# A change to a kernel

A Trainium2 kernel in Tile. Each change is traced through the code before it is run; then its result is given, and at the end why.

## The inputs

From the reference program:

~~~python
D_MODEL = 1024
BATCH = 1
SEQ = 1024
DEPTH = 1
CHUNK = 64
PLE_DIM = 256
N_MIXERS = 3
LN_EPS = 1e-5
DEEPNORM_ALPHA = (2 * DEPTH) ** 0.25
DEEPNORM_BETA = (8 * DEPTH) ** -0.25
A_HEADS = 4
A_DK = D_MODEL // 8
A_DV = D_MODEL // 4
A_CONV = 4
B_HEADS = 4
B_DK = D_MODEL // 8
B_DV = D_MODEL // 4
B_RANK = 16
B_TAU = 16.0
C_EXPAND = 128
C_HEADS = D_MODEL // C_EXPAND
C_DV = D_MODEL // C_HEADS
N_EXPERTS = 16
N_GROUPS = 4
EXPERTS_PER_GROUP = N_EXPERTS // N_GROUPS
TOP_K = 2
D_EXPERT = D_MODEL // 2
N_A = (DEPTH + N_MIXERS - 1) // N_MIXERS
N_B = (DEPTH + N_MIXERS - 2) // N_MIXERS
N_C = DEPTH // N_MIXERS
A_PROJ = 2 * A_HEADS * A_DK + 2 * A_HEADS * A_DV + 2 * A_HEADS
B_PROJ = 2 * B_HEADS * B_DK + 2 * B_HEADS * B_DV + B_RANK
C_PROJ = 2 * C_HEADS * C_EXPAND + 2 * C_HEADS * C_DV
kernel_name = 'hybrid_mlstm_gla_hgrn2_moe_trunk'
~~~

The reference program's inputs, by name, type and shape:

~~~text
x: float32 [1, 1024, 1024]
p: float32 [1, 1, 1024, 256]
ln1_g: float32 [1, 1024]
ln1_b: float32 [1, 1024]
ln2_g: float32 [1, 1024]
ln2_b: float32 [1, 1024]
mlstm_w_in: float32 [1, 1024, 3080]
mlstm_conv: float32 [1, 4, 1024]
mlstm_gate_b: float32 [1, 8]
mlstm_norm_g: float32 [1, 1024]
mlstm_w_out: float32 [1, 1024, 1024]
gla_w_in: float32 [0, 1024, 3088]
gla_w_a2: float32 [0, 16, 512]
gla_b_a: float32 [0, 512]
gla_norm_g: float32 [0, 1024]
gla_w_out: float32 [0, 1024, 1024]
hgrn_w_in: float32 [0, 1024, 4096]
hgrn_lb: float32 [1, 1024]
hgrn_norm_g: float32 [0, 1024]
hgrn_w_out: float32 [0, 1024, 1024]
router_w: float32 [1024, 16]
router_b: float32 [16]
exp_w_gate: float32 [1, 16, 1024, 512]
exp_w_up: float32 [1, 16, 1024, 512]
exp_w_down: float32 [1, 16, 512, 1024]
ple_w_proj: float32 [1, 256, 1024]
ple_w_gate: float32 [1, 1024, 1024]
~~~

## The kernel

This version passes the check below. Parts that the changes do not touch are left out, as marked.

~~~python
import math
from contextlib import ExitStack
from functools import partial
import numpy as np
import concourse.bacc as bacc
import concourse.bass as bass
import concourse.tile as tile
from concourse import mybir
from concourse.bass_utils import run_bass_kernel_spmd
F32 = mybir.dt.float32
F32R = mybir.dt.float32r
BF = mybir.dt.bfloat16
# ... lines 13 to 16 left out
PSUM = bass.MemoryType.PSUM
DRAM = bass.MemoryType.DRAM
T = 1024
D = 1024
NT = T // 128
ND = D // 128
H = 4
DK = 128
DV = 256
NE = 16
DE = 512
NF = DE // 128
PLE = 256
EPS = 1e-5
ALPHA = 2.0 ** 0.25
KSCALE = DK ** -0.5
BIG = 1.0e38
NMINI = 8
OVER = 128 * NE + 64 * NMINI
NOVER = 16
ORDER = [r for p in zip(range(NMINI), range(NMINI, NE)) for r in p] + list(range(NE - NMINI, NMINI))
POOL_SHARE = 4
POOL_PHASE = 0
# ... lines 40 to 48 stand in the diff
PR = 300
PR1 = 200
ZB = 4
IAT = 1
TH = 1
TV = 1
ADG = 1
ZG = (1, 2, 3, 4, 5, 6, 7)
HS, HV, HG = 1024, 1024, 1024
NB = dict(xg=2, xt=2, ht=2, yo=2, e=2)
def trunk(ctx, tc, io, out):
    nc = tc.nc
    V, S, G, PE, SP = nc.vector, nc.scalar, nc.gpsimd, nc.tensor, nc.sync
    def pool(name, bufs=1, **kw):
        return tc.tile_pool(name=name, bufs=bufs, **kw)
    def f32(ap):
        return ap.bitcast(F32)
    CONV = [None]
    MM = []
    def split(hi, lo, src, eng=None):
        n = src.shape[-1]
        part = lambda a, i, w: a[..., i:i + w] if w < n else a
        eng = eng or V
        wh = HS if n == 2048 else n
        wl = (HV if eng is V else HG) if n == 2048 else n
        for i in range(0, n, wh):
            CONV[0] = S.activation(part(hi, i, wh), part(src, i, wh), AF.Copy)
        for i in range(0, n, wl):
            ins = eng.tensor_tensor(part(lo, i, wl), part(src, i, wl), part(f32(hi), i, wl), op=ALU.subtract)
        return ins
    def product(ps, terms, start=True, stop=True):
        n = len(terms)
        for i, (a, b) in enumerate(terms):
            ins = PE.matmul(ps, a, b, start=start and i == 0, stop=stop and i == n - 1)
        MM.append(ins.ins)
    const = ctx.enter_context(pool("const"))
    dram = ctx.enter_context(tc.tile_pool(name="dram", bufs=1, space=DRAM))
# ... lines 86 to 88 left out
    x1_d = dram.tile([T, D], F32, name="x1_d")
# ... lines 90 to 92 left out
    identr = const.tile([128, 128], F32R, name="identr")
# ... lines 94 to 99 left out
    slot = rt.tile([128, 2, NT], I32, name="slot")
# ... lines 101 to 110 left out
    slots1 = rt.tile([128, 192], BF, name="slots1")
    tokid = rt.tile([128, NT, 2], BF, name="tokid")
    pcol = rt.tile([128, 1], F32, name="pcol")
    trb = rt.tile([128, 2, 128], BF, name="trb")
    rb = rt.tile([128, NE], F32, name="rb")
    LG = rt.tile([128, NT, NE], F32, name="LG")
# ... lines 117 to 120 left out
    AB = rt.tile([128, NE, NT], BF, name="AB")
    RS = rt.tile([128, NE, NT], BF, name="RS")
    def routing_constants(p):
        s192 = p.tile([128, 1056], F32, name="s192", tag="wr", bufs=3)[:, :192]
        tk0 = p.tile([128, 1056], F32, name="tk0", tag="wr", bufs=3)[:, :2 * NT].rearrange("p (c i) -> p c i", c=NT)
        S.dma_start(c16, io["c16"].to_broadcast([128, 3, NE]))
        S.dma_start(pcol, io["pcol"])
        S.dma_start(s192, io["s192"].to_broadcast([128, 192]))
        S.dma_start(tk0, io["tokid"])
        S.dma_start(rb, io["rb"].to_broadcast([128, NE]))
# ... lines 131 to 137 left out
    pw = ExitStack()
    with ExitStack() as pa:
        xpool = pa.enter_context(pool("xT"))
        wpool = pa.enter_context(pool("wA"))
        pmm = pa.enter_context(pool("pmm", bufs=3, space=PSUM))
        pr = ExitStack()
        rp = pr.enter_context(pool("rec", bufs=2, side="right"))
        psm = pr.enter_context(pool("psm", bufs=2, space=PSUM, side="right"))
        pnu = pr.enter_context(pool("pnu", bufs=2, space=PSUM, side="right"))
        puu = pr.enter_context(pool("puu", bufs=1, space=PSUM, side="right"))
# ... lines 148 to 150 left out
        XH = [xpool.tile([128, ND, 512], F32R, name=f"xh{i}") for i in range(2)]
        XL = [xpool.tile([128, ND, 512], F32R, name=f"xl{i}") for i in range(2)]
        def load_x(half, k2):
            raw = rp.tile([128, T], F32, name="xr", tag="qk", bufs=4)
# ... lines 155 to 157 left out
        def load_w(src, n):
            raw = wpool.tile([128, 1056], F32, name="wr", tag="wr", bufs=3)[:, :n]
            SP.dma_start(raw, src)
            hi = wpool.tile([128, 1056], F32R, name="wh", tag="wh", bufs=4)[:, :n]
            lo = wpool.tile([128, 1056], F32R, name="wl", tag="wl", bufs=4)[:, :n]
            split(hi, lo, raw)
            return hi, lo
        QK = {}
        def qk_units(*us, first=False):
# ... lines 167 to 171 left out
            for half in range(2):
                ps = {u: pmm.tile([128, 512], F32, name="mm") for u in us}
# ... lines 174 to 193 left out
        def vo_product(ps, w, t):
            half, o = divmod(t, 4)
            for k in range(ND):
                wh, wl = w[k // 4]
                xh = XH[half][:, k, 128 * o:128 * o + 128]
                xl = XL[half][:, k, 128 * o:128 * o + 128]
# ... lines 200 to 203 left out
        def v_unit(h):
            n = 264 if h == 0 else 256
            w = vo_weights(io["wv0"] if h == 0 else io["wv"][h - 1], n)
            for t in range(NT):
                ps = pmm.tile([128, 512], F32, name="mm")
# ... lines 209 to 219 left out
        def o_unit(h, w):
            for t in range(NT):
                ps = pmm.tile([128, 512], F32, name="mm")
                vo_product(ps[:, :256], w, t)
                sg = wpool.tile([128, 256], F32, name="sg", bufs=2)
# ... lines 225 to 230 left out
        def gates():
# ... lines 232 to 242 left out
            mm = rp.tile([H, 3, NT], F32, name="mrow", bufs=1)
            mx = rp.tile([H, NT + 1], F32, name="mst", bufs=1)
            V.memset(mx[:, 0:1], 0.0)
            pt = psm.tile([128, 128], F32, name="sm")
# ... lines 247 to 249 left out
            br = [pmm.tile([128, 512], F32, name="mm") for _ in range(2)]
# ... lines 251 to 262 left out
            wi = rp.tile([128, NT, 128], F32, name="wi", tag="wt", bufs=2)[:H]
# ... lines 264 to 286 left out
        def rec(h):
# ... lines 288 to 296 left out
            q, kk = QK[2 * h], QK[2 * h + 1]
            C = CH = CL = None
            small = lambda name: rp.tile([128, 128], F32R, name=name)
            for c in range(NT):
# ... lines 301 to 308 left out
                ph, pl = small("ph"), small("pl")
                split(ph, pl, P)
                vh, vl = VH[h, c], VL[h, c]
                nu = pnu.tile([128, 258], F32, name="nu")
                if c:
                    qs = rp.tile([128, 128], F32, name="qs")
                    G.tensor_tensor(qs, q[:, cs], wb[:, c], op=ALU.mult)
                    sh, sl = small("sh"), small("sl")
                    split(sh, sl, qs, G)
                    product(nu, [(sh, CH), (sh, CL), (sl, CH)], True, False)
                product(nu, [(ph, vh), (ph, vl), (pl, vh)], c == 0, True)
                nb = rp.tile([128, 256], F32, name="nb", bufs=3)
                S.activation(nb, nu[:, :256], AF.Copy)
                SP.dma_start(num_d[c, :, h], nb)
# ... lines 323 to 328 left out
                PE.transpose(kn, kk[:, cs], ident)
                uh, ul = small("uh"), small("ul")
                sc = wks[:, c, h:h + 1]
                S.activation(uh, kn, AF.Copy, scale=sc)
                V.scalar_tensor_tensor(ul, kn, sc, f32(uh), op0=ALU.mult, op1=ALU.subtract)
                U = puu.tile([128, 258], F32, name="U")
                product(U, [(uh, vh), (uh, vl), (ul, vh)])
# ... lines 336 to 343 left out
                split(CH, CL, C)
        S.dma_start(cm, io["cm"])
        S.dma_start(taps, io["taps"])
        S.dma_start(gbias, io["gbias"].to_broadcast([128, 2 * H]))
        S.dma_start(sel, io["sel"])
        V.tensor_copy(identr, ident)
# ... lines 350 to 352 left out
        V.memset(epsa, EPS / ALPHA ** 2)
# ... lines 354 to 358 left out
        for h in range(H):
            rec(h)
            if h == 1:
                zt = rp.tile([128, T], F32, name="zt", tag="mb", bufs=1)
                G.memset(zt, 0.0)
                for i in range(NOVER):
                    SP.dma_start(y_d[OVER + 128 * i:OVER + 128 * i + 128], zt)
# ... lines 366 to 373 left out
        pr.close()
        wo = pw.enter_context(pool("wout", side="right", reuse_waits="tile"))
        yp = pw.enter_context(pool("yp", side="right", reuse_waits="tile"))
        ptr = ctx.enter_context(pool("ptr2", bufs=3, space=PSUM, side="right", reuse_waits="tile"))
        pix = ctx.enter_context(pool("pix2", bufs=1, space=PSUM, side="right", reuse_waits="tile"))
        routing_constants(wpool)
        ng = wo.tile([128, ND], F32, name="ng")
        S.dma_start(ng, io["ng"])
        rr = wo.tile([128, ND, NE], F32, name="rr")
        lncol = wo.tile([128, 2, ND], F32, name="lncol")
        S.dma_start(rr, io["rw"])
        S.dma_start(lncol, io["lncol"])
# ... lines 386 to 388 left out
        V.tensor_tensor(rd, rd, flo, op=ALU.max)
        V.reciprocal(rd, rd)
        V.tensor_tensor(tmp, rd, rd, op=ALU.mult)
        V.tensor_tensor(tmp, tmp, ssq, op=ALU.mult)
        S.activation(tmp, tmp, AF.Sqrt, bias=epsc, scale=1.0 / DV)
        V.reciprocal(tmp, tmp)
        V.tensor_tensor(hs, rd, tmp, op=ALU.mult)
        WH, WL = [], []
        def load_wout(k):
            raw = wpool.tile([128, 1056], F32, name="wr", tag="wr", bufs=3)[:, :D]
            SP.dma_start(raw, io["wout"][:, k])
            wh = wo.tile([128, D], F32R, name=f"woh{k}")
            wl = wo.tile([128, D], F32R, name=f"wol{k}")
            S.activation(wh, raw, AF.Copy, scale=ng[:, k:k + 1])
            V.scalar_tensor_tensor(wl, raw, ng[:, k:k + 1], f32(wh), op0=ALU.mult, op1=ALU.subtract)
            WH.append(wh)
            WL.append(wl)
        o_unit(2, w2)
        for k in range(ND):
            if k == 2:
# ... lines 409 to 428 stand in the diff
            SP.dma_start(nm, num_d[t])
            SP.dma_start(sg, sig_d[t])
            for h in range(H):
                V.scalar_tensor_tensor(nm[:, h], nm[:, h], hs[:, h, t:t + 1], sg[:, h],
                                       op0=ALU.mult, op1=ALU.mult)
            yh = yp.tile([128, D], F32R, name="yh")
            yl = yp.tile([128, D], F32R, name="yl")
# ... lines 436 to 442 stand in the diff
        return rawp.tile([128, 2048], F32, name="wraw")
    pmm = ctx.enter_context(pool("pmm2", bufs=4, space=PSUM, reuse_waits="tile"))
    HOME = {}
    def mt(shape, dt, name, tag=None, **kw):
        return HOME[tag or name].tile(shape, dt, name=name, tag=tag or name, **{"bufs": 2, **kw})
    def home(p, names):
        HOME.update({n: p for n in names.split()})
    pieces = [0]
    PIECES = {}
    def new_piece(kind):
        p = PIECES[kind]
        p.append(p.pop(0))
        lo = p[-1].tile([128, 2048], F32R, name="wlo")
        return p[-1].tile([128, 2048], F32R, name="whi"), lo
    def split_piece(raw, shape, into, eng=None):
        hi, lo = new_piece(into) if isinstance(into, int) else into
        pieces[0] += 1
        split(hi, lo, raw, eng or (G if pieces[0] % 4 == 0 else V))
        a, b = shape
        return (hi.rearrange("p (a b) -> p a b", a=a), lo.rearrange("p (a b) -> p a b", a=a))
    QUEUE, clock = [], [0]
    def queue_piece(raw, shape, kind):
        hi, lo = new_piece(kind)
        pieces[0] += 1
        eng = G if pieces[0] % 4 == 0 else V
        left = [2]
        def chunk(c):
            S.activation(hi[:, c], raw[:, c], AF.Copy)
            eng.tensor_tensor(lo[:, c], raw[:, c], f32(hi)[:, c], op=ALU.subtract)
            left[0] -= 1
        for i in range(2):
            QUEUE.append(partial(chunk, slice(1024 * i, 1024 * i + 1024)))
        a, b = shape
        return (hi.rearrange("p (a b) -> p a b", a=a), lo.rearrange("p (a b) -> p a b", a=a), left)
# ... lines 477 to 484 left out
    def load_part(fetch, m, eng=None):
        res = []
        for half in range(2):
            shape = (4, 512) if m < 2 else (2, D)
            if fetch is None:
                res.append(split_piece(RAW[m, half], shape, m, eng and eng[half]))
            else:
                raw = new_raw()
                fetch(raw, m, half)
                res.append(queue_piece(raw, shape, m))
        return res
    def find_tokens(e, parts, nt=NT, p=None, pi=None):
        pi = pi or pix.tile([128, 512], F32, name="pi")
        new = p.tile if p else mt
        idx = [new([128, 1], I32, name="idx", bufs=3) for _ in parts]
        idf = new([128, 2, 2], F32, name="idf", bufs=1)
        for j, (a, b) in enumerate(parts):
            for c in range(nt):
                PE.matmul(pi[:b - a, 2 * j:2 * j + 2], e[:, c, a:b], tokid[:, c], start=c == 0, stop=c == nt - 1)
        for j, (a, b) in enumerate(parts):
            V.tensor_copy(idf[:b - a, j], pi[:b - a, 2 * j:2 * j + 2])
            V.tensor_tensor(idx[j][:b - a], idf[:b - a, j, 0:1], idf[:b - a, j, 1:2], op=ALU.add)
        return idx
    def gather_x(idx, n, rows=T):
        xg = mt([128, D], F32, name="xg")
        GATH[0] = G.indirect_dma_start(out=xg[:n], out_offset=None, in_=x1_d[:rows],
                                       in_offset=bass.IndirectOffsetOnAxis(ap=idx[:n, :1], axis=0))
        return xg, n
    def cut(xg, n):
        xh = mt([128, D], F32R, name="xh", bufs=1)
        xl = mt([128, D], F32R, name="xl", bufs=1)
        LAST[0] = split(xh[:n], xl[:n], xg[:n])
        return xh, xl
    def tr_full(res, hi, lo, nk, name):
        both = nk == NF and mt([128, 2, nk, 128], F32R, name=name)
        for i, src in enumerate((hi, lo)):
            dst = both[:, i] if both else mt([128, nk, 128], F32R, name=f"{name}{i}")
            res.append(dst)
            for q in range(nk // 4):
                pt = ptr.tile([128, 4, 128], F32R, name="tr")
                for k in range(4):
                    kk = 4 * q + k
                    PE.transpose(pt[:, k], src[:, 128 * kk:128 * kk + 128], identr)
                with tc.high_priority(offset=200):
                    if i == 0:
                        CONV[0] = S.activation(dst[:, 4 * q:4 * q + 4], f32(pt), AF.Copy)
                    else:
                        LAST[0] = V.tensor_copy(dst[:, 4 * q:4 * q + 4], f32(pt))
                yield
    def tr_mini(res, hi, lo, nk, name):
        dst = mt([128, nk, 128], F32R, name=name, bufs=1)
        res.append(dst)
        for q in range(nk // 4):
            pt = ptr.tile([128, 4, 128], F32R, name="tr")
            for k in range(4):
                kk = 4 * q + k
                for i, src in enumerate((hi, lo)):
# ... lines 542 to 547 left out
    def first_full(res, x, w):
        ps = pmm.tile([128, 512], F32, name="mm")
        res.append(ps)
        xh, xl = x
# ... lines 552 to 556 left out
    def first_mini(res, x, w, name):
        ps = pmm.tile([128, 512], F32, name="mm")
        for k in range(ND):
            wh, wl = use(w[k // 4])
            product(ps, [(x[0][:, k], wh[:, k % 4]), (x[0][:, k], wl[:, k % 4])], k == 0, k == ND - 1)
            if k == ND - 1:
                dst = mt([64, DE], F32, name=name, bufs=1)
# ... lines 564 to 566 left out
    def part(f, *a):
        res = []
        return res, f(res, *a)
    def run(chain, n=NT * NE, also=None, first=0, every=1):
        for i, _ in zip(range(n), chain):
            tick()
            if also and i >= first and (i - first) % every == 0:
                next(also, None)
        if also:
            for _ in also:
                pass
    def now(chain):
        for _ in chain:
            pass
# ... lines 581 to 584 left out
    def silu(g, n):
        sg = mt([128, DE], F32, name="sg", bufs=1)
# ... lines 587 to 591 left out
    def halves(sg, n):
        hb = mt([128, 2, DE], F32R, name="hh", bufs=1)
        hh, hl = hb[:, 0], hb[:, 1]
        split(hh[:n], hl[:n], sg[:n])
        return hh, hl
    def full_out(h, w, dst):
        hh, hl = h
        yo = mt([128, D], F32, name="yo")
        for n in range(2):
            ps = pmm.tile([128, 512], F32, name="mm")
            ns = slice(512 * n, 512 * n + 512)
            for k in range(NF):
                wh, wl = use(w[k // 2])
                product(ps, [(hh[:, k], wh[:, k % 2, ns]), (hh[:, k], wl[:, k % 2, ns]),
                             (hl[:, k], wh[:, k % 2, ns])], k == 0, k == NF - 1)
                if k == NF - 1:
                    S.activation(yo[:, ns], ps, AF.Copy)
                    if n:
                        dst(yo)
                yield
    def mini_out(h, w, dst):
        yo = mt([128, D], F32, name="yo")
        for n in range(2):
            ps = pmm.tile([128, 512], F32, name="mm")
            ns = slice(512 * n, 512 * n + 512)
            for k in range(NF):
                wh, wl = use(w[k // 2])
                product(ps, [(h[0][:, k], wh[:, k % 2, ns]), (h[0][:, k], wl[:, k % 2, ns])],
                        k == 0, k == NF - 1)
                if k == NF - 1:
                    fold(ps, yo[:64, ns])
                    if n:
                        dst(yo)
                yield
    LAST, GATH = [None], [None]
    FETCH, IDX, X, XM, WG, WU, WD, EM = ({} for _ in range(8))
    mini = lambda i: ORDER[i] < NMINI
    def fetcher(r):
        if r == 0:
            FETCH[0] = lambda raw, m, half: SP.dma_start(raw, W3[m][0, half])
            return
        ev = SP.value_load(rid[0:1, ORDER[r]:ORDER[r] + 1], min_val=0, max_val=NE - 1)
        def fetch(raw, m, half):
            SP.dma_start(raw, W3[m][bass.ds(ev, 1), half].rearrange("o p f -> (o p) f"))
        FETCH[r] = fetch
    def mark(r):
        width = 192 if mini(r) else 128
        v = val[:, ORDER[r]]
        e = mt([128, NT, 192], BF, name="e")
# ... lines 641 to 643 left out
    def locate(r):
        idx = find_tokens(EM[r], [(0, 128), (128, 192)] if mini(r) else [(0, 128)])
        X[r] = gather_x(idx[0], 128)
        if mini(r):
            XM[r] = gather_x(idx[1], 64)
    def cut_rows(r):
        X[r] = cut(*X[r])
    def cut_mini(r):
        XM[r] = cut(*XM[r])
    def turn(r):
        parts, X[r] = X[r], []
        return tr_full(X[r], *parts, ND, "xt")
    def turn_mini(r):
        parts, XM[r] = XM[r], []
        return tr_mini(XM[r], *parts, ND, "xm")
    def extra_piece(src, kind):
        raw = new_raw()
        SP.dma_start(raw, src)
        return queue_piece(raw, (2, D), kind)
    def embed(ts):
        for t in ts:
            if t % 2 == 0:
                pbuf = new_raw().rearrange("p (a d) -> p a d", a=2)
            PP.append(pbuf[:, t % 2])
            for n in range(2):
                ns = slice(512 * n, 512 * n + 512)
                ps = pmm.tile([128, 512], F32, name="mm")
                for k in range(2):
                    ts = slice(128 * t, 128 * t + 128)
                    product(ps, [(pxt[0][:, k, ts], pwt[0][:, k, ns]), (pxt[0][:, k, ts], pwt[1][:, k, ns]),
                                 (pxt[1][:, k, ts], pwt[0][:, k, ns])], k == 0, k == 1)
                S.activation(PP[t][:, ns], ps, AF.Copy)
    PP = []
    pm_, pe_ = ExitStack(), ExitStack()
    with ExitStack() as pb_:
        sp = pb_.enter_context(pool("outs", reuse_waits="tile"))
        op = pb_.enter_context(pool("outp", bufs=2, reuse_waits="tile"))
        RW = sp.tile([128, ND, 2, NE], F32R, name="RW", bufs=1)
        RZ = sp.tile([128, ND, 2, NE], F32R, name="RZ", bufs=1)
        st2 = sp.tile([32, NE], F32, name="st2", bufs=1)
        S.dma_start(st2, io["st2"])
        gr = sp.tile([128, 2, ND, NE], F32, name="gr", bufs=1)
        ones = sp.tile([128, 128], F32, name="ones", bufs=1)
        cs = sp.tile([128, 2, NE], F32, name="cs", bufs=1)
        V.memset(ones, 1.0)
        for i in range(2):
            V.tensor_tensor(gr[:, i], rr, lncol[:, i, :, None].to_broadcast([128, ND, NE]), op=ALU.mult)
        split(RW[:, :, 0], RW[:, :, 1], gr[:, 0])
        V.tensor_copy(RZ[:, :, 0], f32(RW[:, :, 0]))
        V.memset(f32(RZ[:, :, 1]), 0.0)
        V.tensor_reduce(cs, gr.rearrange("p a k e -> p a e k"), axis=AX.X, op=ALU.add)
        pc = pix.tile([128, 512], F32, name="pi")
# ... lines 696 to 716 stand in the diff
            V.reciprocal(mv[:, 2:3], mv[:, 2:3])
            V.scalar_tensor_tensor(mv[:, 3:4], mv[:, 0:1], -1.0, mv[:, 2:3], op0=ALU.mult, op1=ALU.mult)
# ... lines 719 to 728 stand in the diff
            else:
# ... lines 730 to 747 stand in the diff
            tmp_ = lambda *sh: sp.tile([128, *sh], F32, name=f"sel{len(tmps)}_{n}", bufs=1 if n > 1 else 2)
            tmps = []
            def new(*sh):
                t = tmp_(*sh)
                tmps.append(t)
                return t
            over = lambda a, k: a[:, :, None].to_broadcast([128, n, k])
            flat = lambda a: a.rearrange("p c g -> p (c g)")
            lg, sc = LG[:, c0:c1], SC[:, c0:c1]
            bm, sm, sl = new(n), new(n), new(n, NE)
            V.tensor_reduce(bm, lg, axis=AX.X, op=ALU.max)
            tt(sc, lg, over(bm, NE), op=ALU.subtract)
            S.activation(sc, sc, AF.Exp)
            V.tensor_reduce(sm, sc, axis=AX.X, op=ALU.add)
            V.reciprocal(sm, sm)
# ... lines 763 to 779 left out
            def first_max(o, a, k, inv=False):
                V.tensor_reduce(bm, a, axis=AX.X, op=ALU.max)
# ... lines 782 to 786 left out
                    tt(o, o, r, op=ALU.mult)
                V.tensor_reduce(bm, o, axis=AX.X, op=ALU.max)
                if n == 1:
                    V.tensor_scalar(o, o, bm, -BIG if inv else None, op0=ALU.is_lt if inv else ALU.is_equal,
                                    **(dict(op1=ALU.mult) if inv else {}))
                else:
                    tt(o, o, over(bm, k), op=ALU.is_lt if inv else ALU.is_equal)
                    if inv:
                        V.tensor_scalar(o, o, -BIG, None, op0=ALU.mult)
            first_max(t2, t1, 4, True)
            tt(s4, s4, flat(t2)[:, :, None].to_broadcast([128, n * 4, 4]), op=ALU.add)
            first_max(OH[:, 0, c0:c1], sl, NE)
            V.scalar_tensor_tensor(sl, OH[:, 0, c0:c1], -3.0 * BIG, sl, op0=ALU.mult, op1=ALU.add)
            first_max(OH[:, 1, c0:c1], sl, NE)
# ... lines 801 to 809 stand in the diff
            PE.matmul(p[:, 8:9], trb[:, 1], inc[:, EARLY - 1:EARLY], start=True, stop=True)
            v = val0[:, :EARLY]
            V.scalar_tensor_tensor(v, p[:, :EARLY], 128.0, ab, op0=ALU.is_lt, op1=ALU.mult)
            V.scalar_tensor_tensor(v, p[:, :EARLY], 1.0, v, op0=ALU.add, op1=ALU.mult)
# ... lines 814 to 870 stand in the diff
        home(pm_.enter_context(pool("moem", reuse_waits="tile")), "xm hm gs us fold e")
        last = NE - 1
        first_slot = lambda i: 128 * ORDER[i] + 64 * min(ORDER[i], NMINI)
        space = [mt([128, D], F32, name="space", tag=f"xt{i}") for i in range(2)]
        used = [0, 0]
        def carve(*shape):
            n = math.prod(shape)
            j = 0 if used[0] + n <= D else 1
            v = space[j][:, used[j]:used[j] + n]
            used[j] += n
            assert used[j] <= D
            if len(shape) > 1:
                names = "abc"[:len(shape)]
                v = v.rearrange(f"p ({' '.join(names)}) -> p {' '.join(names)}", **dict(zip(names, shape)))
# ... lines 885 to 891 left out
        def fetch(r, m):
            return load_part(FETCH[r], m)
        def out_full(r, h):
            b0 = first_slot(r)
            return full_out(h, WD[r], lambda yo: SP.dma_start(y_d[b0:b0 + 128], yo))
        def out_mini(r, h):
            b0 = first_slot(r) + 128
            return mini_out(h, WD[r], lambda yo: SP.dma_start(y_d[b0:b0 + 64], yo[:64]))
        WU[0] = load_part(None, 1, eng=[dict(V=V, G=G)[c] for c in EU])
        g, chain = part(first_full, X[0], WG[0])
        now(chain)
        WD[0] = fetch(0, 2)
        incl = mt([128, 2 * D], BF, name="incl", tag="xg")[:, :NE * NT].rearrange("p (e c) -> p e c", e=NE)
        V.tensor_tensor_scan(flat(incl), flat(RS), flat(AB), 0.0, op0=ALU.mult, op1=ALU.add)
        pp = pmm.tile([128, 512], F32, name="mm")
        cntp, prefp = pp[:, NT * NE:NT * NE + NE], pp[:, :NT * NE]
        PE.matmul(prefp, trb[:, 0], flat(AB), start=True, stop=False)
        PE.matmul(prefp, trb[:, 1], flat(incl), start=False, stop=True)
        PE.matmul(cntp, trb[:, 1], incl[:, :, NT - 1], start=True, stop=True)
        prefs = carve(NE, NT)
        pref = prefs.rearrange("p e c -> p c e")
        cnt, key, rank, cap, base, ob, idr, exc, osl, dlt, zero16 = (r1() for _ in range(11))
# ... lines 914 to 916 left out
        V.tensor_scalar(prefs[:, 0, EARLY:], prefs[:, 0, EARLY:], skip, None, op0=ALU.subtract)
        V.scalar_tensor_tensor(val0, prefs[:, 0], 192.0, AB[:, 0], op0=ALU.is_lt, op1=ALU.mult)
        V.scalar_tensor_tensor(val0, prefs[:, 0], 1.0, val0, op0=ALU.add, op1=ALU.mult)
        with tc.high_priority(offset=PRE):
            eb = mt([128, NT, 64], BF, name="eb", tag="ht")
            for c in range(NT):
                V.tensor_scalar(eb[:, c], slots1[:, 128:192], val0[:, c:c + 1], None, op0=ALU.is_equal)
            XM[0] = gather_x(find_tokens(eb, [(0, 64)])[0], 64)
        V.scalar_tensor_tensor(key, cntp, 16.0, keyb, op0=ALU.mult, op1=ALU.add)
# ... lines 926 to 928 left out
        V.tensor_reduce(rank, big, axis=AX.X, op=ALU.add)
        V.tensor_scalar(cap, rank, float(NMINI), 64.0, op0=ALU.is_lt, op1=ALU.mult)
        tt(big2, cols(rank), rows(io16), op=ALU.is_equal)
        V.tensor_scalar(cap, cap, 128.0, None, op0=ALU.add)
# ... lines 933 to 935 left out
        V.tensor_reduce(idr, big2, axis=AX.X, op=ALU.add)
        V.scalar_tensor_tensor(v1, pref, 1.0, fit, op0=ALU.add, op1=ALU.mult)
# ... lines 938 to 944 left out
        V.tensor_reduce(rk, qk, axis=AX.X, op=ALU.add)
        V.tensor_reduce(va, pk, axis=AX.X, op=ALU.add)
# ... lines 947 to 953 left out
        V.tensor_scalar(base, rank, float(NMINI), 64.0, op0=ALU.min, op1=ALU.mult)
        V.scalar_tensor_tensor(base, rank, 128.0, base, op0=ALU.mult, op1=ALU.add)
# ... lines 956 to 961 left out
        V.tensor_reduce(ob, ob8, axis=AX.X, op=ALU.add)
        V.memset(zero16, 0.0)
        V.tensor_tensor_scan(oend, ob, zero16, 0.0, op0=ALU.add, op1=ALU.add)
        tt(obase, oend, ob, op=ALU.subtract)
        V.tensor_copy(trips, oend[:, NE - 1:NE])
        V.scalar_tensor_tensor(osl, obase, 128.0, cap, op0=ALU.mult, op1=ALU.subtract)
        V.tensor_scalar(osl, osl, float(OVER), None, op0=ALU.add)
# ... lines 969 to 972 left out
        tt(smat, smat, fit, op=ALU.add)
        for k in range(2):
            tt(qk[:, k], OH[:, k], smat, op=ALU.mult)
        V.tensor_reduce(slf, qk, axis=AX.X, op=ALU.add)
        V.tensor_copy(slot, slf)
        for k in range(2):
            tt(qk[:, k], OH[:, k], SC, op=ALU.mult)
        V.tensor_reduce(wtk, qk, axis=AX.X, op=ALU.add)
        wsum = carve(NT)
        tt(wsum, wtk[:, 0], wtk[:, 1], op=ALU.add)
        V.tensor_scalar(wsum, wsum, ALPHA, None, op0=ALU.mult)
        V.reciprocal(wsum, wsum)
        tt(wtk, wtk, wsum[:, None, :].to_broadcast([128, 2, NT]), op=ALU.mult)
        V.memset(cur, 0.0)
# ... lines 987 to 993 stand in the diff
        u, chain = part(first_full, X[0], WU[0])
        run(chain)
        hf = halves(gated(sg, u[0], 128), 128)
        cut_mini(0)
        chain = turn_mini(0)
        now(chain)
        gm, chain = part(first_mini, XM[0], WG[0], "gs")
        run(chain, 4)
        fetcher(1)
        fetcher(2)
        ht, tchain = part(tr_full, *hf, NF, "ht")
        now(tchain)
        run(chain)
        WG[1] = fetch(1, 0)
        chain = out_full(0, ht)
        run(chain, 2)
        locate(1)
        mark(2)
        run(chain)
        sg = silu(gm[0], 64)
        um, chain = part(first_mini, XM[0], WU[0], "us")
        run(chain, 4)
        cut_rows(1)
        run(chain)
        WU[1] = fetch(1, 1)
        sg = gated(sg, um[0], 64)
        now(turn(1))
        hm = halves(sg, 64)
# ... lines 1022 to 1024 left out
        g, chain = part(first_full, X[1], WG[1])
        run(chain, 5)
        hmt, c2 = part(tr_mini, *hm, NF, "hm")
        now(c2)
        run(chain)
        sg = silu(g[0], 128)
        WG[2] = fetch(2, 0)
        run(out_mini(0, hmt))
        WD[1] = fetch(1, 2)
        for r in range(1, NE):
            if r + 2 < NE:
                fetcher(r + 2)
            u, chain = part(first_full, X[r], WU[r])
            run(chain, 2)
# ... lines 1039 to 1042 left out
            if r == 1:
                run(chain, also=turn(2), first=2)
                cut_mini(2)
            elif r < last and mini(r + 1):
                run(chain, also=turn_mini(r + 1), first=2, every=2)
            else:
                run(chain)
            hf = halves(gated(sg, u[0], 128), 128)
            if mini(r):
                sg = silu(gm[0], 64)
                um, chain = part(first_mini, XM[r], WU[r], "us")
                run(chain)
                sg = gated(sg, um[0], 64)
            if r < last:
                WU[r + 1] = fetch(r + 1, 1)
            else:
                WU[NE] = [extra_piece(io["pgw"][i], 1) for i in range(2)]
            ht, tchain = part(tr_full, *hf, NF, "ht")
            if r < last:
                g, chain = part(first_full, X[r + 1], WG[r + 1])
                if mini(r):
                    run(chain, 4)
                    now(tchain)
                    hm = halves(sg, 64)
                    if r + 2 < NE:
                        cut_rows(r + 2)
                    run(chain)
                elif r == 1:
                    run(chain, also=turn_mini(2), first=4, every=2)
                else:
                    run(chain)
                if r + 2 < NE and not mini(r + 1):
                    WG[r + 2] = fetch(r + 2, 0)
            now(tchain)
            if r < last:
                sg = silu(g[0], 128)
            if r < last and mini(r + 1):
                gm, chain = part(first_mini, XM[r + 1], WG[r + 1], "gs")
                run(chain, 4)
                if r + 2 < NE:
                    cut_rows(r + 2)
                run(chain)
                if r + 2 < NE:
                    WG[r + 2] = fetch(r + 2, 0)
            if r + 1 == last:
                pwt = extra_piece(io["ppw"], 0)
                pxt = extra_piece(io["pt"], 0)
            if r == last:
                raws = [new_raw() for _ in range(2)]
# ... lines 1092 to 1113 left out
        with tc.If(n_over > 0), tc.For_i(0, n_over):
            ohb = mt([128, 2, NE], F32, name="ohb", tag="ohb", bufs=1)
# ... lines 1116 to 1119 left out
            ef = mt([128, 4], F32, name="ef", bufs=1)
            V.tensor_reduce(ef[:, 0:1], ohb[:, 0], axis=AX.X, op=ALU.add)
            wi = mt([128, 4], I32, name="wi", bufs=1)
# ... lines 1123 to 1128 left out
            def fetch(m):
                for half in range(2):
                    G.indirect_dma_start(out=own[half][1], out_offset=None,
                                         in_=W3[m].rearrange("e i p f -> (e i p) f"),
                                         in_offset=bass.IndirectOffsetOnAxis(ap=wi[:, half:half + 1], axis=0))
# ... lines 1134 to 1140 left out
            svb = mt([128, 2, NT], BF, name="svb", bufs=1)
# ... lines 1142 to 1147 left out
            idx = find_tokens(e2[:, 0], [(0, 128)])[0]
# ... lines 1149 to 1157 left out
            ht, chain = part(tr_full, *hf, NF, "ht")
            now(chain)
            hh, hl = ht
            for k in range(NF):
                wh, wl = W[k // 2]
                for n in range(2):
                    ns = slice(512 * n, 512 * n + 512)
                    product(gu[n], [(hh[:, k], wh[:, k % 2, ns]), (hh[:, k], wl[:, k % 2, ns]),
                                    (hl[:, k], wh[:, k % 2, ns])], k == 0, k == NF - 1)
            yo = mt([128, D], F32, name="yo")
# ... lines 1168 to 1174 left out
        op = pe_.enter_context(pool("fin", bufs=2, reuse_waits="tile"))
        AD = G if ADG else V
        def sums2(t):
            ts = slice(128 * t, 128 * t + 128)
            y = [op.tile([128, D], F32, name=f"y{k}") for k in range(2)]
            for k in range(2):
                G.indirect_dma_start(out=y[k], out_offset=None, in_=y_d,
                                     in_offset=bass.IndirectOffsetOnAxis(ap=slot[:, k, t:t + 1], axis=0))
# ... lines 1183 to 1189 left out
            bs = mt([128, 2, 6], F32, name="bs")
            for n in range(2):
                V.bn_stats(bs[:, n], z[:, 512 * n:512 * n + 512])
            mv = mt([128, 4], F32, name="mv", bufs=3)
# ... lines 1194 to 1198 left out
        def norm2(t, z, mv):
            V.scalar_tensor_tensor(z, z, mv[:, 0:1], g2, op0=ALU.subtract, op1=ALU.mult)
            xh = mt([128, D], F32R, name="xh", bufs=1)
            xl = mt([128, D], F32R, name="xl", bufs=1)
# ... lines 1203 to 1207 left out
        def turn2(xh, xl):
            res = []
            for i, src in enumerate((xh, xl)):
                dst = mt([128, ND, 128], F32R, name=f"x2t{i}", tag=f"xt{i}")
                for q in range(2):
                    pt = ptr.tile([128, 4, 128], F32R, name="tr")
                    for k in range(4):
                        kk = 4 * q + k
# ... lines 1216 to 1227 left out
        with tc.high_priority(offset=PR):
# ... lines 1229 to 1232 left out
        with tc.high_priority(offset=PR):
            x2t = turn2(*x2)
        with tc.high_priority(offset=PR1):
            Z[1] = sums2(1)
            x2 = norm2(1, *Z[1])
        for t in range(NT):
# ... lines 1239 to 1246 left out
            for n in range(2):
                ns = slice(512 * n, 512 * n + 512)
                ps = pmm.tile([128, 512], F32, name="mm")
# ... lines 1250 to 1309 left out
def _build(nc, shapes):
    io = {n: nc.dram_tensor(n, s, F32, kind="ExternalInput").ap() for n, s in shapes.items()}
# ... lines 1312 to 1320 left out
~~~

## The check

Each version is built for the chip and then run in the instruction-level simulator with its race detector on. The run must end, and the outputs must be finite and agree with the reference within bounds. A version can fail by a data race, a semaphore race, a deadlock, NaN or inf, wrong values, a read of memory that it has not written, or a refusal by the build. The simulator fills memory that was never written with NaN and refuses most reads of bytes that still belong to an earlier tile. Tile gives a tile its slot at its first write; tiles of one tag take their slots in the order in which the code first writes them, while other ready work may be reordered; a deadlock over slots is found when the kernel is built.

## Change 1, to the kernel above

~~~diff
--- before.py
+++ after.py
@@ -40,9 +40,10 @@
 EARLY = 6
 RATE = 2
 THM = 5
-MAN = lambda E: {E.PE, E.Activation, E.DVE, E.Pool}
+MAN = lambda E: {E.Activation, E.DVE, E.Pool}
 PRE = 300
-PK = 4
+YS = 1
+PRZ = 200
 EG = 'GG'
 EU = 'VG'
 NPP = 0
@@ -409,20 +410,21 @@
                 w3 = o_weights(3)
             load_wout(k)
         def transposed(p, hi, lo, tagbase):
-            res = []
-            for i, src in enumerate((hi, lo)):
-                dst = p.tile([128, ND, 128], F32R, name=f"{tagbase}{i}")
+            res = [p.tile([128, ND, 128], F32R, name=f"{tagbase}{i}") for i in range(2)]
+            def steps():
                 for half in range(2):
-                    pt = ptr.tile([128, 4, 128], F32R, name="tr")
-                    for k in range(4):
-                        kk = 4 * half + k
-                        PE.transpose(pt[:, k], src[:, 128 * kk:128 * kk + 128], identr)
-                    if i == 0:
-                        S.activation(dst[:, 4 * half:4 * half + 4], f32(pt), AF.Copy)
-                    else:
-                        V.tensor_copy(dst[:, 4 * half:4 * half + 4], f32(pt))
-                res.append(dst)
-            return res
+                    for i, src in enumerate((hi, lo)):
+                        pt = ptr.tile([128, 4, 128], F32R, name="tr")
+                        for k in range(4):
+                            kk = 4 * half + k
+                            PE.transpose(pt[:, k], src[:, 128 * kk:128 * kk + 128], identr)
+                        dst = res[i][:, 4 * half:4 * half + 4]
+                        if i == 0:
+                            S.activation(dst, f32(pt), AF.Copy)
+                        else:
+                            V.tensor_copy(dst, f32(pt))
+                        yield
+            return res, steps()
         def mixed(t, p):
             nm = yp.tile([128, H, DV], F32, name="nm")
             sg = yp.tile([128, H, DV], F32, name="sgm")
@@ -436,7 +438,9 @@
             split(yh, yl, nm.rearrange("p h e -> p (h e)"), G)
             return transposed(p, yh, yl, "yt")
         o_unit(3, w3)
-        yt = mixed(0, yp)
+        yt, chain = mixed(0, yp)
+        for _ in chain:
+            pass
     W3 = (io["eg"], io["eu"], io["ed"])
     rawp = ctx.enter_context(pool("wraw", bufs=4, reuse_waits="tile"))
     def new_raw():
@@ -696,21 +700,27 @@
         PE.matmul(pc[:, :2 * NE], ones, cs.rearrange("p a e -> p (a e)"), start=True, stop=True)
         V.tensor_copy(cs.rearrange("p a e -> p (a e)"), pc[:, :2 * NE])
         MV = {}
-        def project(t, yt, ps, n):
+        def project(t, yt):
             yth, ytl = yt
-            ns = slice(512 * n, 512 * n + 512)
-            for k in range(ND):
-                product(ps, [(yth[:, k], WH[k][:, ns]), (yth[:, k], WL[k][:, ns]),
-                             (ytl[:, k], WH[k][:, ns])], k == 0, k == ND - 1)
-        def norm1(t, z, xr):
+            z = op.tile([128, D], F32, name="zres")
+            xr = op.tile([128, D], F32, name="xres")
+            SP.dma_start(xr, io["x"][128 * t:128 * t + 128])
             bs = sp.tile([128, 2, 6], F32, name="bs", bufs=2)
             xh = op.tile([128, D], F32R, name="xh2")
             xl = op.tile([128, D], F32R, name="xl2")
+            ZX[t] = z, (xh, xl)
             for n in range(2):
                 ns = slice(512 * n, 512 * n + 512)
-                V.scalar_tensor_tensor(z[:, ns], xr[:, ns], ALPHA, PSZ[t, n], op0=ALU.mult, op1=ALU.add)
-                split(xh[:, ns], xl[:, ns], z[:, ns], V if t == NT - 1 else G)
-                V.bn_stats(bs[:, n], z[:, ns])
+                ps = pmm.tile([128, 512], F32, name="mm")
+                for k in range(ND):
+                    product(ps, [(yth[:, k], WH[k][:, ns]), (yth[:, k], WL[k][:, ns]),
+                                 (ytl[:, k], WH[k][:, ns])], k == 0, k == ND - 1)
+                    if k == ND - 1:
+                        with tc.high_priority(offset=PRZ):
+                            V.scalar_tensor_tensor(z[:, ns], xr[:, ns], ALPHA, ps, op0=ALU.mult, op1=ALU.add)
+                            split(xh[:, ns], xl[:, ns], z[:, ns], V if n or t == NT - 1 else G)
+                            V.bn_stats(bs[:, n], z[:, ns])
+                    yield
             mv = sp.tile([128, 4], F32, name="mv", bufs=3)
             V.bn_aggr(mv[:, 0:2], bs)
             S.activation(mv[:, 2:3], mv[:, 1:2], AF.Sqrt, bias=epsc)
@@ -719,10 +729,9 @@
             shift = sp.tile([128, NE], F32, name="shift", bufs=3)
             V.scalar_tensor_tensor(shift, cs[:, 0], mv[:, 3:4], cs[:, 1], op0=ALU.mult, op1=ALU.add)
             MV[t] = mv, shift
-            return xh, xl
         def store1(t, z):
             mv = MV[t][0]
-            if t == NT - 1 and "GG" != "SV":
+            if t == NT - 1:
                 S.activation(z, z, AF.Identity, bias=mv[:, 3:4], scale=mv[:, 2:3])
                 G.tensor_tensor(z, z, g1, op=ALU.mult)
                 G.tensor_tensor(z, z, b1, op=ALU.add)
@@ -730,18 +739,23 @@
                 V.scalar_tensor_tensor(z, z, mv[:, 0:1], g1, op0=ALU.subtract, op1=ALU.mult)
                 V.scalar_tensor_tensor(z, z, mv[:, 2:3], b1, op0=ALU.mult, op1=ALU.add)
             return SP.dma_start(x1_d[128 * t:128 * t + 128], z)
-        def logits(t, x):
-            xth, xtl = transposed(op, *x, "xt")
+        def logits(t):
+            xt, turn = transposed(op, *ZX[t][1], "xt")
+            yield from turn
             pl = pix.tile([128, 512], F32, name="pi")
             for k in range(ND):
-                product(pl[:32, :128], [(RW[:, k].rearrange("p a e -> p (a e)"), xth[:, k]),
-                                        (RZ[:, k].rearrange("p a e -> p (a e)"), xtl[:, k])],
+                product(pl[:32, :128], [(RW[:, k].rearrange("p a e -> p (a e)"), xt[0][:, k]),
+                                        (RZ[:, k].rearrange("p a e -> p (a e)"), xt[1][:, k])],
                         k == 0, k == ND - 1)
-            lt = sp.tile([32, 128], F32, name="lt", bufs=2)
-            V.tensor_copy(lt, pl[:32, :128])
+            with tc.high_priority(offset=PRZ):
+                lt = sp.tile([32, 128], F32, name="lt", bufs=2)
+                V.tensor_copy(lt, pl[:32, :128])
+            yield
             PE.matmul(pl[:, 256:256 + NE], lt, st2, start=True, stop=True)
             mv, shift = MV[t]
-            V.scalar_tensor_tensor(LG[:, t], pl[:, 256:256 + NE], mv[:, 2:3], shift, op0=ALU.mult, op1=ALU.add)
+            with tc.high_priority(offset=PRZ):
+                V.scalar_tensor_tensor(LG[:, t], pl[:, 256:256 + NE], mv[:, 2:3], shift, op0=ALU.mult, op1=ALU.add)
+            yield
         def select(c0, c1):
             n = c1 - c0
             tt = V.tensor_tensor
@@ -801,9 +815,9 @@
             tt(AB[:, :, c0:c1].rearrange("p e c -> p c e"), OH[:, 0, c0:c1], OH[:, 1, c0:c1], op=ALU.add)
         def first_tokens():
             ab = AB[:, 0, :EARLY]
-            inc = yp.tile([128, EARLY], BF, name="inc", tag="sgm")
-            e = yp.tile([128, EARLY, 128], BF, name="e0", tag="nm")
-            p = pmm.tile([128, 512], F32, name="mm")
+            inc = sp.tile([128, EARLY], BF, name="inc")
+            e = yp.tile([128, EARLY, 128], BF, name="e0", tag="sgm")
+            p = pix.tile([128, 512], F32, name="pi")
             V.tensor_tensor_scan(inc, RS[:, 0, :EARLY], ab, 0.0, op0=ALU.mult, op1=ALU.add)
             PE.matmul(p[:, :EARLY], trb[:, 0], ab, start=True, stop=False)
             PE.matmul(p[:, :EARLY], trb[:, 1], inc, start=False, stop=True)
@@ -814,57 +828,73 @@
             for c in range(EARLY):
                 V.tensor_scalar(e[:, c], slots1[:, :128], v[:, c:c + 1], None, op0=ALU.is_equal)
             V.tensor_scalar(skip, p[:, 8:9], 128.0, 128.0, op0=ALU.min, op1=ALU.subtract)
-            return find_tokens(e, [(0, 128)], EARLY, sp, p[:, 16:32])[0]
-        PSZ, RAW = {}, {}
+            yield
+            idx = find_tokens(e, [(0, 128)], EARLY, sp, p[:, 16:32])[0]
+            xg = op.tile([128, D], F32, name="xg0", tag="xres")
+            GATH[0] = G.indirect_dma_start(out=xg, out_offset=None, in_=x1_d[:128 * EARLY],
+                                           in_offset=bass.IndirectOffsetOnAxis(ap=idx, axis=0))
+            xh = op.tile([128, D], F32R, name="xh0", tag="xh2")
+            xl = op.tile([128, D], F32R, name="xl0", tag="xl2")
+            split(xh, xl, xg)
+            X[0] = xh, xl
+            yield
+        ZX, RAW = {}, {}
+        manual = ExitStack()
+        manual.enter_context(tc.manual_schedule(engines={mybir.EngineType.PE}))
+        lchain = fchain = None
         for t in range(NT):
+            chain = project(t, yt)
+            run(chain, 2)
+            if t == EARLY + 1:
+                run(chain, 1)
+                fchain = first_tokens()
+                with tc.high_priority(offset=PRE):
+                    next(fchain)
             if t:
-                logits(t - 1, xs)
-                if t == EARLY - 1:
+                lchain = logits(t - 1)
+                run(lchain, 2)
+                run(chain, 2)
+                run(lchain, 2)
+                run(chain, 3)
+                run(lchain, 1)
+                if fchain:
                     with tc.high_priority(offset=PRE):
+                        next(fchain)
+                run(chain, 2)
+                run(lchain, 1)
+                with tc.high_priority(offset=PRE):
+                    if t == EARLY - 1:
                         select(0, t)
-                elif t >= EARLY:
-                    with tc.high_priority(offset=PRE):
+                    elif t >= EARLY:
                         select(t - 1, t)
-                        if t == EARLY:
-                            idx0 = first_tokens()
-            for n in range(2):
-                ps = pmm.tile([128, 512], F32, name="mm")
-                PSZ[t, n] = ps
-                project(t, yt, ps, n)
-                if n == 0 and t + 1 < NT:
-                    ytn = mixed(t + 1, op)
-            yt = ytn
-            if t == NT - 1:
-                pw.close()
-                home(pe_.enter_context(pool("moe", side="right", reuse_waits="tile")),
-                     "xh xl xt0 xt1 ht sg hh yo idx idf ohb ef wi svb bs mv")
-                wp = [pe_.enter_context(pool(f"moew{i}", side="right", reuse_waits="tile")) for i in range(2)]
-                PIECES[0] = wp
-                home(pe_.enter_context(pool("moex", side="right", reuse_waits="tile")), "xg")
-                fetcher(0)
-                with tc.high_priority(offset=PRE):
-                    X[0] = cut(*gather_x(idx0, 128, 128 * EARLY))
-                    WG[0] = load_part(None, 0, eng=[dict(V=V, G=G)[c] for c in EG])
-                    now(turn(0))
-            xr = op.tile([128, D], F32, name="xres")
-            SP.dma_start(xr, io["x"][128 * t:128 * t + 128])
-            if t == 4:
-                with tc.issue_after(stored.ins):
-                    for m in range(2):
-                        for half in range(2):
-                            RAW[m, half] = new_raw()
-                            SP.dma_start(RAW[m, half], W3[m][0, half])
-            z = op.tile([128, D], F32, name="zres")
-            xs = norm1(t, z, xr)
+                store1(t - 1, ZX[t - 1][0])
             if t == 0:
                 g1 = op.tile([128, D], F32, name="g1", bufs=1)
                 b1 = op.tile([128, D], F32, name="b1", bufs=1)
                 S.dma_start(g1, io["ln1_g"].to_broadcast([128, D]))
                 S.dma_start(b1, io["ln1_b"].to_broadcast([128, D]))
-            if t == NT - 1:
-                logits(t, xs)
-                select(t, NT)
-            stored = store1(t, z)
+            if t + 1 < NT:
+                yt, ychain = mixed(t + 1, op)
+                run(chain, NT * NE, ychain, YS)
+            if t == 4:
+                for m in range(2):
+                    for half in range(2):
+                        RAW[m, half] = new_raw()
+                        SP.dma_start(RAW[m, half], W3[m][0, half])
+            run(chain)
+        pw.close()
+        home(pe_.enter_context(pool("moe", side="right", reuse_waits="tile")),
+             "xh xl xt0 xt1 ht sg hh yo idx idf ohb ef wi svb bs mv")
+        wp = [pe_.enter_context(pool(f"moew{i}", side="right", reuse_waits="tile")) for i in range(2)]
+        PIECES[0] = wp
+        home(pe_.enter_context(pool("moex", side="right", reuse_waits="tile")), "xg")
+        fetcher(0)
+        lchain = logits(NT - 1)
+        now(turn(0))
+        WG[0] = load_part(None, 0, eng=[dict(V=V, G=G)[c] for c in EG])
+        now(lchain)
+        select(NT - 1, NT)
+        store1(NT - 1, ZX[NT - 1][0])
     with pe_:
         wp = [pe_.enter_context(pool(f"moew{i}", reuse_waits="tile")) for i in range(2, 6)]
         PIECES[1], PIECES[2] = wp[:2], wp[2:]
@@ -987,7 +1017,6 @@
         V.memset(cur[:, 0:1], float(OVER - 1))
         mark(1)
         n_over = nc.values_load(trips[0:1, 0:1], min_val=0, max_val=NOVER)
-        manual = ExitStack()
         E = mybir.EngineType
         manual.enter_context(tc.manual_schedule(engines=MAN(E)))
         sg = silu(g[0], 128)
~~~

### Trace

Step 1. Inventory, in diff order.
- `MAN` loses `E.PE`. `PK` goes; `YS = 1` and `PRZ = 200` come.
- `transposed` becomes a generator of 4 steps. It uses tag "tr" in `ptr` (3 PSUM slots) and takes two result tiles up front.
- `mixed(0, yp)` is drained at once.
- `project` becomes a generator of 16 steps. It owns z, xr, xh2, xl2 and one `pmm` tile "mm" per half, and then the statistics.
- `store1` has a simpler condition.
- `logits` becomes a generator: 4 transposes, then the `pl` product with the copy to `lt`, then LG. `pl` has tag "pi" in `pix`.
- `first_tokens` becomes a generator of two steps. `inc` moves to `sp`, `e` to tag "sgm", and `p` moves from `pmm` to `pix` tag "pi". It also gathers into "xres" and cuts into "xh2"/"xl2".
- The loop over t is rewritten under `tc.manual_schedule(engines={PE})`. `pw.close()` and the pools for the next phase move behind it.
- The later `manual = ExitStack()` is removed; the same stack is entered again with `MAN`.

Step 2. Does `run(chain, 2)` swallow an extra step? `zip(range(n), chain)` draws from `range` first, so it stops before touching the chain again. Each `run` takes exactly n steps, and the counts below are exact.

Step 3. `project`, trip t = 0. `run(chain, 2)` does k = 0, 1 of n = 0. There is no `logits`. g1 and b1 are loaded, then `mixed(1, op)` is traced and `run(chain, NT * NE, ychain, YS)` finishes the other 14 steps. From i = 1 it advances the transposes of tile 1, and `for _ in also` drains any remainder. `yt` is rebound, but the running generator already bound `yth, ytl` to the old one at its first step. That place holds.

Step 4. Middle trip t = 3. The chain runs 2, then 2 transposes of tile 2, chain 2, 2 more transposes, chain 3 (7 so far), then lchain's fifth step: `pl` is written and copied to `lt`. Then chain 2 and lchain's sixth step: `PE.matmul(pl[:, 256:256 + NE], lt, st2...)` and LG. `pl(2)` has its last reader there, before `pl(3)` is written in the next trip. One "pi" slot is enough. The `lt` copy depends only on products already in front of it on PE, so the order closes.

Step 5. Double-buffered tags in `op` at t = 3: xh2(3) takes the slot of xh2(1). Its readers, the transposes of `logits(1)`, ran in trip 2. zres(3) takes the slot of zres(1), stored by `store1(1)` in trip 2. Both are released by work already in front.

Step 6. Does the gather see all its rows? It reads `x1_d[:128 * EARLY]`, tiles 0 to 5. `store1(5)` is traced in trip 6 and the gather in trip 7. The read after write on DRAM is a tracked dependency, so the rows are there. `select(0, 5)` runs at t = 5 and `select(5, 6)` at t = 6, so AB for chunks 0 to 5 is written before `first_tokens`.

Step 7. `e` with tag "sgm" in `yp`: the last "sgm" tile is that of `mixed(7)`, traced in trip 6. Its readers are the multiplies on nm. No `mixed` follows in trip 7, and `pw.close()` comes after the loop. `inc` is a new tag in `sp`, small, and written by the scan before the matmul reads it.

Step 8. Tag "pi" in trip t = 7. The pool is `pool("pix2", bufs=1, space=PSUM, ...)`, so it has one slot. The sequence is:
- `run(chain, 2)`, `run(chain, 1)`: project(7), k = 0 to 2.
- `next(fchain)`: `p = pix.tile(..., name="pi")`, first written by `PE.matmul(p[:, :EARLY], trb[:, 0], ab, ...)`. The generator yields after `skip`; `p` is kept for the second step.
- `run(lchain, 2)`, chain 2, `run(lchain, 2)`: four transposes of tile 6.
- chain 3 (8 done), then `run(lchain, 1)`: the fifth step, `pl = pix.tile([128, 512], F32, name="pi")`, and 16 matmuls write it.
- `next(fchain)`: `find_tokens(e, [(0, 128)], EARLY, sp, p[:, 16:32])`, whose matmuls write `p` and whose `V.tensor_copy(idf..., pi...)` reads it.

Is `p` released before `pl` needs its slot? Tile frees a slot only when all accessors of the tile are done, and accessors of `p` include the matmuls and the copy in the second step. `pl` therefore waits for `find_tokens`.

Step 9. Could the scheduler put the `find_tokens` matmuls first? They do not depend on `pl`, so a free scheduler might, and `high_priority(offset=PRE)` would favour them. But the loop stands inside `manual.enter_context(tc.manual_schedule(engines={mybir.EngineType.PE}))`, which keeps PE in written order. There the first matmul into `pl` stands before the matmuls into `p[:, 16:32]`. PE's next instruction needs a slot that only a later PE instruction can free. Another slot would close this, but `bufs=1` gives none; the banks are ptr 3 + pix 1 + pmm 4 = 8, all in use.

Step 10. Does the old form have this cycle? There `p` was a `pmm` tile with four slots, and `first_tokens` was traced whole, with no `pi` tile first written between its halves. The cycle comes from the move to `pix` together with the split.

Step 11. Remaining places. xh0 with tag "xh2": xh2(7) was first written at chain step 8, before the second fchain step, so xh0 takes the slot of xh2(6), whose transposes are already in front. xg0 takes the slot of xres(6), whose last reader is in trip 6. After the loop, `logits(7)` reads xh2(7), the other slot. `turn(0)` uses X[0] = (xh, xl), full 128-row tiles. `manual` is still a live ExitStack when entered again. The body of `tick` is left out; nothing is concluded from it.

Step 12. Weighing. No value fault, data race or illegal operand was found. The one fault is the single "pi" slot at t = 7: `p` is held across `pl`'s first write, with both later uses fixed in order on PE. It does not depend on timing, and the build's slot allocation should meet it before any simulation. The forecast is a deadlock over slots. The remaining doubt is whether manual order binds slot waits as strictly as its name says.

Verdict before the run: it deadlocks (chance of passing: 4 in 100).

### Result

The version deadlocked.

~~~text
DeadlockException: Deadlock detected!
Tile wraw_6191 (needed by I-6192, InstDMACopy from kernel.py::635) is waiting for a slot of tag 'wraw' (without tag= or offset=, a tile's tag is its name) of pool 'wraw' (bufs=4); all of that tag's slots are held by wraw_5399, wraw_5401, wraw_5403, wraw_5405.
Tile pi_5880 (needed by I-5881, InstMatmult from kernel.py::83) is waiting for a slot of tag 'pi' (without tag= or offset=, a tile's tag is its name) of pool 'pix2' (bufs=1); all of that tag's slots are held by pi_5821.
If the tiles on a line above must be live at the same time, raise bufs= for their tag or give some of them another tag.
  line 1347, in kernel: _build(nc, {n: a.shape for n, a in arrays.items()})
  line 1342, in _build: with tile.TileContext(nc, schedule_with_timeline_sim=True) as tc, ExitStack() as ctx:
~~~

## Trying a fix

Steps 8 and 9 found it: pi_5821 is `p`, pi_5880 is `pl`, first written by `product` at line 83. wraw_6191 likely waits behind it. Resuming `fchain` before the fifth `lchain` step frees `p` first and keeps its move to `pix`.

~~~diff
--- before.py
+++ after.py
@@ -857,8 +857,8 @@
                 run(lchain, 2)
                 run(chain, 3)
-                run(lchain, 1)
                 if fchain:
                     with tc.high_priority(offset=PRE):
                         next(fchain)
+                run(lchain, 1)
                 run(chain, 2)
                 run(lchain, 1)
~~~

The `find_tokens` matmuls now precede `pl` on PE, and their inputs come from work already in front, so `p` is released before `pl` takes the slot. xh2(7) is still first written before xh0, and the transposes of tile 6 still precede it. The four raw tiles free once their splits run. The main doubt is a second fault behind this one, in the left-out lines or in the later PE order. Chance of passing: 83 in 100.

The patched version passed the check.

The run confirms that resuming `fchain` before the fifth `lchain` step removes the deadlock, and that the `wraw` wait went with it; the patched version was not run on a chip. The patch cures the fault for the check and keeps `p` in `pix`. It gives up placing the `pl` products of tile 6 ahead of `find_tokens`. Returning `p` to `pmm` is another place to mend.

## Why change 1 failed

The deciding rule is Tile's: a slot is released only after the last access to its tile. The PE order comes from the code's `manual_schedule`, so a release that rests on later PE work never comes. Step 10 names the move to `pix` and the split; the third part of the cycle is that the change put the loop under `manual_schedule` for PE, where the old code made its `manual` stack only after the loop.

On a chip. The build stops while the instructions are being ordered, so no program exists and nothing reaches a chip.

The trace in hindsight. The cause found is the real one. Steps 8 and 9 decided it, and their counts hold: the chain stands at 3, 5, then 8 steps before the fifth step of `lchain`, and the banks are 3 + 1 + 4 = 8. Step 9 named another slot as a way to close it; the patched version keeps one slot and changes the written order instead. The failing run settles the doubt of step 12: the manual order binds the slot wait. The trace did not foresee the second line of the message, on `wraw`. Step 11 left `tick` open, since its body is left out. No second fault was named, and none showed in the passing run.

To carry over. When a helper is cut into a generator whose tile lives across a yield, and its engine is kept in written order, count that tile and the tiles of the same tag that are live with it between the two halves, and compare the count with `bufs`.
